# A change to a kernel

A Trainium2 kernel in raw Bass. Each change is traced through the code before it is run; then its result is given, and at the end why.

## The inputs

From the reference program:

~~~python
D_MODEL = 1024
BATCH = 1
SEQ = 512
DEPTH = 1
N_MEM = 256
D_MIX = D_MODEL
D_HYENA = D_MIX // 2
HYENA_GROUPS = 8
HYENA_ORDER = 2
D_MLSTM = D_MIX - D_HYENA
MLSTM_HEADS = 4
MLSTM_HEAD_DIM = D_MLSTM // MLSTM_HEADS
MLSTM_CHUNK = 64
FILTER_BANDS = 16
FILTER_EMB = 1 + 2 * FILTER_BANDS
FILTER_HIDDEN = 64
FILTER_DIRS = 2
FILTER_CH = HYENA_ORDER * FILTER_DIRS * D_HYENA
FILTER_OUT_SCALE = 0.05
DECAY_TARGET = 1e-2
SHORT_DECAY_PCT = 0.3
LONG_DECAY_PCT = 1.5
XATTN_HEADS = 4
XATTN_HEAD_DIM = D_MODEL // XATTN_HEADS
D_FF = 4 * D_MODEL
EPS = 1e-6
HY_COLS = (HYENA_ORDER + 1) * D_HYENA
ML_QK_COLS = 2 * D_MLSTM
ML_GATE_COLS = 4 * MLSTM_HEADS
D_IN_PROJ = HY_COLS + ML_QK_COLS + 2 * D_MLSTM + ML_GATE_COLS
CHUNK = 64
CONV_WIDTH = D_MODEL
CONV_GROUPS = 16
CONV_K = 3
LRU_WIDTH = D_MODEL
LRU_HEADS = 16
LRU_HEAD_DIM = LRU_WIDTH // LRU_HEADS
LRU_CONV_K = 4
LRU_C = 8.0
D_FF_2 = ((-(-8 * D_MODEL // 3)) + 255) // 256 * 256
RMS_EPS = 1e-6
def setup_inputs(seed=0):
    out = dict(first_inputs(seed))
    for name, value in second_inputs(seed + 1).items():
        if name != "x":
            out[name + "_2"] = value
    return out
def setup_inputs(seed=0):
    import zlib
    import numpy as np
    out = dict(_drawn_inputs(seed))
    spreads = {}
    factors = {'hy_filt_freq1': 8.0,
     'hy_filt_freq2': 8.0,
     'hy_norm_g': 4.124,
     'ml_conv_b': 4.245,
     'ml_norm_g': 3.862,
     'norm_x_g': 8.0,
     'norm_mem_g': 8.0,
     'norm_ff_g': 2.793,
     'lru_ba_2': 24.096,
     'lru_bx_2': 8.0,
     'gate_bias_2': 8.0,
     'ln2_g_2': 4.804}
    for name, (base, spread) in spreads.items():
        noise = np.random.default_rng([zlib.crc32(name.encode()), seed]).standard_normal(out[name].shape)
        drawn = base * np.exp(spread * noise) if base else spread * noise
        out[name] = jnp.asarray(drawn.astype(out[name].dtype))
    for name, factor in factors.items():
        out[name] = (out[name] * factor).astype(out[name].dtype)
    return out
~~~

## The kernel

This version passes the check below. Parts that the changes do not touch are left out, as marked.

~~~python
import math
from contextlib import ExitStack
import numpy as np
import concourse.bass as bass
from concourse import mybir
F32 = mybir.dt.float32
F32R = mybir.dt.float32r
ALU = mybir.AluOpType
ACT = mybir.ActivationFunctionType
AX = mybir.AxisListType
P = 128
T = 512
TT = T // P
HALF = T // 2
D = 1024
KT = D // P
MEM = 256
EPS = 1e-6
RING = 4
STRIP = 8 * P
N_VO, N_SPEC, N_GATE, N_QK, N_Z, N_HY = 8, 2, 1, 8, 12, 3
N_KV, N_SQ, N_FF, N_IN, N_MG, N_FFN = 16, 8, 64, 48, 32, 68
# ... lines 23 to 33 left out
S_MG = S_IN + N_IN
S_WO2 = S_MG + N_MG
S_FFN = S_WO2 + N_SQ
# ... lines 37 to 41 left out
E_GATE = 0
# ... lines 43 to 45 left out
E_WQ = E_WOUT + N_SQ
E_XO = E_WQ + N_SQ
E_FF = E_XO + N_SQ
E_IN = E_FF + N_FF
E_MG = E_IN
E_WO2 = E_MG + N_MG
E_FFN = E_WO2 + N_SQ
# ... lines 53 to 69 left out
KB = 1024
# ... lines 71 to 78 left out
    def add(self, ins):
        ins.then_inc(self.sem, 1)
        self.n += 1
    def sync(self):
        self.eng.wait_ge(self.sem, self.off + self.n)
    def loop(self, times, per):
        return _ChainLoop(self, times, per)
class _ChainLoop:
    def __init__(self, chain, times, per):
        self.chain, self.times, self.per = chain, times, per
    def __enter__(self):
        self.cm = self.chain.eng.Fori(0, self.times)
        i = self.cm.__enter__()
        self.n0, self.off0 = self.chain.n, self.chain.off
        self.chain.off = self.off0 + i * self.per
        return i
    def __exit__(self, *exc):
        c = self.chain
        if exc[0] is None:
            assert c.n - self.n0 == self.per, (c.n - self.n0, self.per)
        c.off = self.off0
        c.n = self.n0 + self.per * self.times
        return self.cm.__exit__(*exc)
def build(nc, A, out):
    ctx = ExitStack()
    with ctx:
        def at(name, cols, offset, dt=F32):
            return nc.alloc_sbuf_tensor_at("m_" + name, [P, cols], dt, offset=SBUF0 + offset)
        def sem(name):
            return ctx.enter_context(nc.semaphore(name))
        raw = at("raw", RING * STRIP, 0)
        w_lo = at("w_lo", RING * STRIP, 0, F32R)
        w_hi = at("w_hi", RING * STRIP, 16 * KB, F32R)
# ... lines 112 to 119 stand in the diff
        taps = [at("taps0", 16 * T // 2, 32 * KB, F32R), at("taps1", 12 * T, 96 * KB, F32R),
                at("taps2", 8 * T, 136 * KB + 128, F32R), at("taps3", 2 * T, 188 * KB + 128, F32R),
                at("taps4", 2 * T, 192 * KB + 3584, F32R)]
        w3 = at("w3", 2 * T, 152 * KB + 128)
        decay = at("decay", TT * T, 156 * KB + 128)
        sd_a = at("sd_a", 2 * T, 164 * KB + 128)
        damp = [sd_a, at("odd0", 2 * T, 168 * KB + 128), at("odd1", 2 * T, 176 * KB + 128),
                at("even0", 2 * T, 180 * KB + 128)]
        hid = at("hid", T, 172 * KB + 128)
        hneg = at("hneg", T, 174 * KB + 128)
        feat = at("feat", T + 192, 176 * KB + 128)
        red = at("red", T, 179 * KB + 128)
        xs = at("xs", 2 * T, 184 * KB + 128)
        gate_sum = at("gate_sum", 2 * T, 184 * KB + 128)
        Hc = at("Hc", 2 * TT * T, 152 * KB + 128)
        Hs = at("Hs", 2 * TT * T, 168 * KB + 128)
        far_hi = at("far_hi", STRIP, 72 * KB, F32R)
        far_lo = at("far_lo", STRIP, 76 * KB, F32R)
        near_hi = at("near_hi", STRIP, 88 * KB, F32R)
        near_lo = at("near_lo", STRIP, 92 * KB, F32R)
        kept_hi, kept_lo = {FAR: far_hi, NEAR_KEPT: near_hi}, {FAR: far_lo, NEAR_KEPT: near_lo}
        TM = at("TM", 16 * T, 96 * KB)
        VX = at("VX", 4 * TT * (P + 1), 128 * KB)
        QK = at("QK", 8 * T, 136 * KB + 128)
        cbuf = at("cbuf", 2 * T, 188 * KB + 128)
        ctmp = at("ctmp", T, 46 * KB)
        pbuf = at("pbuf", T + 2, 192 * KB + 5632)
        W = at("W", 2 * 10 * P, 32 * KB)
        gM = at("gM", 2 * T, 42 * KB)
        gF = at("gF", 2 * T, 32 * KB)
        gA = at("gA", 2 * T, 36 * KB)
        gE = at("gE", 2 * T, 108 * KB)
        gX = at("gX", 2 * T, 112 * KB)
        gY = at("gY", 2 * T, 116 * KB)
        spread = [at("spread0", T, 112 * KB), at("spread1", T, 114 * KB)]
        g_kept = nc.dram_tensor("g_kept", (4, 2 * T), F32, kind="Internal").ap()
        ZH = at("ZH", TT * T, 136 * KB + 128, F32R)
        ZL = at("ZL", TT * T, 144 * KB + 128, F32R)
        QH = [at("QH0", 4 * T, 96 * KB, F32R), at("QH1", 4 * T, 128 * KB, F32R)]
# ... lines 159 to 187 stand in the diff
        yA = at("yA", T, 38 * KB)
        a_sq = at("a_sq", T, 40 * KB)
        l_root = at("l_root", T, 42 * KB)
        e0 = at("e0", T, 192 * KB + 3584)
        e1 = at("e1", T, 192 * KB + 5632)
        small = 192 * KB
        const = at("const", NCOL + 4 * P, small + 256)
        sums = at("sums", 16, small + 256 + (NCOL + 4 * P) * 4)
        ident = const[:, NCOL:NCOL + P]
        ones = const[:, NCOL + P:NCOL + 2 * P]
        tri = [const[:, NCOL + 2 * P:NCOL + 3 * P], const[:, NCOL + 3 * P:NCOL + 4 * P]]
        rstd = at("rstd", T, small + 7712)
        s0 = at("s0", T, small + 9760)
        s1 = at("s1", T, small + 11808)
        ex = [s0, s1, at("ex2", T, 116 * KB), at("ex3", T, 118 * KB)]
        acc = at("acc", T, small + 13856)
        misc = at("misc", 80, small + 15904)
        def col(name, k=0, rows=P):
            return const[0:rows, COL[name] + k:COL[name] + k + 1]
        def dcol(name, k):
            return const[:, bass.ds(k + COL[name], 1)]
        ps = ctx.enter_context(nc.psum_tensor("ps", [P, 8, T], F32))
        def tile(buf, k):
            return buf[:, k * T:(k + 1) * T]
        def tap_pair(half, k):
            n = k * 2 + half
            at0 = (0, 4, 10, 14, 15, 16)
            home = next(i for i in range(5) if n < at0[i + 1])
            return taps[home][:, (n - at0[home]) * 2 * T:(n - at0[home] + 1) * 2 * T]
        def tap(kind, half, k):
            return tap_pair(half, k)[:, kind * T:(kind + 1) * T]
        def dtile(buf, k):
            return buf[:, bass.ds(k * T, T)]
        def f(ap):
            return ap.bitcast(F32)
# ... lines 223 to 239 left out
        dchain = sem("dchain")
# ... lines 241 to 330 left out
        hidden = sem("hidden")
# ... lines 332 to 350 left out
        mg_ready = sem("mg_ready")
# ... lines 352 to 362 left out
        def tokens_of(part):
            return slice(part * HALF, (part + 1) * HALF)
        def last_half(part):
            return tile(h, KT - 1)[:, tokens_of(part)]
# ... lines 367 to 385 left out
        def in_order(buf, q, half):
            at0 = q * T + half * HALF
            return buf[:, at0:at0 + HALF].rearrange("p (i s) -> p i s", s=2)
        def dealt(b, half):
            part = ps[:, b, T - 1:HALF - 1:-1] if half else ps[:, b, 0:HALF]
# ... lines 391 to 397 left out
        def _(sp):
# ... lines 399 to 424 left out
            for part in range(2):
                for k in range(0, KT, 2):
                    sp.wait_ge(y_final, part * KT + k + 1)
                    sp.dma_start(out[k, :, tokens_of(part)], tile(h, k)[:, tokens_of(part)]).then_inc(stored, 16)
            sp.wait_ge(stored, 32 * KT)
        @block.gpsimd
        def _(pool):
            def low(slot):
                for part in range(2):
                    c = slice(slot * STRIP + part * (STRIP // 2), slot * STRIP + (part + 1) * (STRIP // 2))
                    nc.gpsimd.tensor_tensor(w_lo[:, c], raw[:, c], f(w_hi[:, c]), ALU.subtract).then_inc(lo_ready, 1)
            def kept_low(n):
                pool.wait_ge(hi_ready, n + 1)
                for part in range(2):
                    k = slice(part * (STRIP // 2), (part + 1) * (STRIP // 2))
                    c = slice(n % RING * STRIP + k.start, n % RING * STRIP + k.stop)
                    nc.gpsimd.tensor_tensor(kept_lo[n][:, k], raw[:, c], f(kept_hi[n][:, k]), ALU.subtract
# ... lines 442 to 452 left out
            def memory_low(part):
                c = slice(part * 4 * MEM, (part + 1) * 4 * MEM)
                pool.wait_ge(mem_high, 4 * part + 4)
                nc.gpsimd.tensor_tensor(NL[:, c], memf[:, c], f(NH[:, c]), ALU.subtract).then_inc(mem_ready, 1)
            def gate_sums(k):
# ... lines 458 to 461 left out
                nc.gpsimd.tensor_tensor(second, first, second, ALU.subtract).then_inc(gates_two, 1)
            def product_low(o, j):
                pool.wait_ge(q_hi, o * (TT - 1) + j + 1)
                b = (j % 2) * 2
                nc.gpsimd.tensor_tensor(QL[:, 2 * j * T:(2 * j + 2) * T], qs[:, b * T:(b + 2) * T],
                                        f(QH[j // 2][:, b * T:(b + 2) * T]), ALU.subtract).then_inc(p_ready, 1)
            for part in range(2):
                pool.wait_ge(hi_first, part + 1)
                c = slice(part * T, (part + 1) * T)
                nc.gpsimd.tensor_tensor(w_lo[:, c], raw[:, c], f(w_hi[:, c]), ALU.subtract).then_inc(lo_ready, 1)
# ... lines 472 to 493 left out
        def _(pe):
            def three(dst, slot, k, xh, xl, first, last):
                return three_of(dst, w_hi, w_lo, slot * KT + k, xh, xl, first, last)
# ... lines 497 to 501 left out
            def strip(n, slot, bank, xh, xl, kt=KT, taken=None, needs=None, counts=None, width=T):
                pe.wait_ge(lo_ready, (n + 1) * 2)
                if taken is not None:
                    pe.wait_ge(evac, taken)
                if needs is not None:
                    pe.wait_ge(*needs)
                for k in range(kt):
                    if counts is not None:
                        pe.wait_ge(counts[0], counts[1] + (k + 1))
                    mm = three(ps[:, bank, 0:width], slot, k, xh[:, k * width:(k + 1) * width],
                               xl[:, k * width:(k + 1) * width], k == 0, k == kt - 1)
                mm.then_inc(pe_done, 1)
            def square(s_first, e_first, xh, xl, ready=None, second=None):
                for u in range(N_SQ):
                    strip(s_first + u, (s_first + u) % RING, u % 4, xh, xl, taken=e_first + u - 3,
                          counts=ready if u == 0 else None)
                    if u == 0 and second is not None:
                        norm(second)
            def norm(n):
                pe.wait_ge(norm_sum, n)
                pe.matmul(ps[:, 7, :], ones, acc[:], start=True, stop=True).then_inc(norm_all, 1)
# ... lines 523 to 574 left out
            def x_columns():
                pe.wait_ge(ld_blocks, 16)
                pe.wait_ge(norm_sum, 1)
                for tt in range(TT):
                    mm = pe.matmul(ps[:, 6, tt:tt + 1], acc[:, tt * P:(tt + 1) * P], ones[:, 0:1], start=True, stop=True)
# ... lines 580 to 592 left out
            for g in range(8):
                part, o, kt = spec_of(g)
# ... lines 595 to 604 left out
                for odd in range(2):
                    if part == 0 and kt == 0:
                        pe.wait_ge(f_pair, UNITS if o else 2 * odd + 2)
                    for k in range(2):
                        u = 4 * o + 2 * odd + k
                        mm = three(ps[:, spec_bank(g, odd), :], n % RING, kt * 4 + odd * 2 + k, tap(part, 0, u),
                                   tap(part, 1, u), k == 0, k == 1)
                    mm.then_inc(pe_done if odd and g % 4 == 3 else spec_mid, 1)
                if g == 1:
                    pe.wait_ge(vo_kept, N_VO)
                    pe.matmul(ps[:, 5, :], ones, acc[:], start=True, stop=True).then_inc(norm_all, 1)
            pe.wait_ge(spec_out, 6)
            strip(S_GATE, S_GATE % RING, 2, XH, XL)
            for u in range(N_QK):
                strip(S_QK + u, (S_QK + u) % RING, (u + 3) % 4, XH, XL,
                      taken=E_GATE + u - 2 if u >= 3 else None, needs=(spec_out, 8) if u == 1 else None)
            def transposed(bank, b):
                for tt in range(TT):
                    c = slice(b * T + tt // 2 * HALF + tt % 2, b * T + (tt // 2 + 1) * HALF, 2)
# ... lines 624 to 632 left out
            def blocks(first, end):
                for b in range(first, end):
# ... lines 635 to 641 left out
                    mm = three(ps[:, 3 - m % 2, :], n % RING, k, tile(XH, k), tile(XL, k), k == 0, k == KT - 1)
# ... lines 643 to 692 left out
            def keys(i):
# ... lines 694 to 703 left out
                for k in range(KT):
                    c = slice(k * MEM, (k + 1) * MEM)
                    mm = three(ps[:, K_BANKS[i], 0:MEM], n % RING, k, NH[:, c], NL[:, c],
# ... lines 707 to 806 left out
            def wout_part(u, ks):
                for k in ks:
                    mm = three(ps[:, u % 4, :], (S_WOUT + u) % RING, k, tile(XH, k), tile(XL if k >= 4 else YM, k),
# ... lines 810 to 829 left out
            def query(u):
                strip(S_WQ + u, (S_WQ + u) % RING, (0, 1, 2, 3, 0, 1, 0, 1)[u], YH, YL,
                      taken=E_WQ + (-3, -2, -1, 0, 1, 2, 5, 6)[u], counts=(x_ready, KT) if u == 0 else None)
# ... lines 833 to 854 left out
            def attended(hd):
# ... lines 856 to 858 left out
                for dt in range(2):
                    for mt in range(2):
                        c = mt * D + (2 * hd + dt) * P
                        mm = pe.matmul(ps[:, 4 + dt, :], V[:, c:c + P], tile(PT, hd % 2 * 2 + mt),
                                       start=(mt == 0), stop=(mt == 1))
                    mm.then_inc(s_o, 1)
            def attended_out(u, ks):
# ... lines 866 to 873 left out
                for k in ks:
                    if u < 3:
                        pe.wait_ge(o_pair, k + 1)
                    mm = three(ps[:, (0, 1, 6, 7)[u % 4], :], (S_XO + u) % RING, k, tile(XH, k), tile(OL, k),
# ... lines 878 to 911 left out
            def ff_up(c, i):
                for u in range(4):
                    first = isinstance(c, int) and i == 0 and u == 0
                    strip(c * 16 + i * 4 + (S_FF + u), (S_FF + u) % RING, u, YH, YL,
                          taken=c * 16 + i * 4 + (E_FF + u - 3), counts=(x_ready, 2 * KT) if first else None)
                    if first:
                        norm(3)
            def ff_down(c):
                with pe.Fori(0, 2) as i:
                    for u in range(4):
                        strip(c * 16 + i * 4 + (S_FF + 8 + u), (S_FF + u) % RING, u, FH, FL,
                              taken=c * 16 + i * 4 + (E_FF + 8 + u - 3), counts=(hidden, c * 8) if u == 0 else None)
# ... lines 924 to 928 left out
                    ff_up(c, i)
                ff_down(c)
            def in_turn(i):
                for v in range(2):
                    mt = i * 2 + v
                    first = isinstance(mt, int) and mt == 0
                    for w in range(5):
                        n = v * 6 + w
                        if first:
                            taken, needs = E_IN + w - 3 if w < 4 else None, None
                        else:
                            taken, needs = None, (in_free[w], mt)
                        strip(i * 12 + (S_IN + n), (S_IN + n) % RING, w, XH, XL, taken=taken, needs=needs,
                              counts=(x_ready, 3 * KT) if first and w == 0 else None)
                        if first and w == 0:
                            norm(4)
                            pe.matmul(ps[:, 6, :], ones, e0[:], start=True, stop=True).then_inc(norm_two, 1)
                    n = v * 6 + 5
                    pe.wait_ge(lo_ready, (i * 12 + (S_IN + n + 1)) * 2)
                    pe.wait_ge(u_pair, mt + 1)
                    if not first:
                        pe.wait_ge(gates_free, mt)
                    for g in range(2):
                        mm = three(ps[:, 5 + g, :], (S_IN + n) % RING, g, uH[:], uL[:], True, True)
                    mm.then_inc(pe_done, 1)
            in_turn(0)
            with pe.Fori(1, 4) as i:
                in_turn(i)
            for w in range(4):
                pe.wait_ge(in_free[w], KT)
            with pe.Fori(0, KT) as m:
                for u, (xh, xl) in enumerate(((XH, XL), (AH, AL), (XH, XL), (BH, BL))):
                    strip(m * 4 + (S_MG + u), (S_MG + u) % RING, u, xh, xl, taken=m * 4 + (E_MG + u - 3),
                          needs={1: (a_ready, KT), 3: (b_ready, KT)}.get(u))
            square(S_WO2, E_WO2, YH, YL, (mg_ready, 0))
            s, e, done = S_FFN, E_FFN, 0
            for size in FFN_CHUNKS:
                if done == 0:
                    for u in range(4):
                        strip(s + u, (s + u) % RING, u, XH, XL, taken=e + u - 3,
                              counts=(x_ready, 4 * KT) if u == 0 else None)
                        if u == 0:
                            norm(5)
                with pe.Fori(0 if done else 1, size // 2) as i:
                    for u in range(4):
                        strip(i * 4 + (s + u), (s + u) % RING, u, XH, XL, taken=i * 4 + (e + u - 3))
                s, e = s + 2 * size, e + 2 * size
# ... lines 976 to 986 stand in the diff
                    pe.wait_ge(summed, 32 + KT - 1)
                pe.wait_ge(half_sq, part + 1)
                for c in (2 * part, 2 * part + 1):
                    tokens = slice(c * P, (c + 1) * P)
                    pe.matmul(ps[:, 7, c:c + 1], acc[:, tokens], ones[:, 0:1], start=True, stop=False)
                    mm = pe.matmul(ps[:, 7, c:c + 1], s1[:, tokens], ones[:, 0:1], start=False, stop=True)
                mm.then_inc(half_cols, 1)
            def half_rows_of(part):
                pe.wait_ge(half_diag, part + 1)
                pe.matmul(ps[:, 5 + part, 0:HALF], ones, e0[:, tokens_of(part)], start=True, stop=True
                          ).then_inc(half_rows, 1)
            n = s + KT - 1
            pe.wait_ge(lo_ready, (n + 1) * 2)
# ... lines 1000 to 1007 stand in the diff
            half_rows_of(0)
            half_columns(1)
            half_rows_of(1)
        @block.scalar
        def _(act):
            def high(n, slot, count):
                act.wait_ge(landed[slot], count * 16)
                c = slice(slot * STRIP, (slot + 1) * STRIP)
                if n in kept_hi:
                    act.wait_ge(pe_done, S_HY)
                    act.activation(kept_hi[n][:], raw[:, c], ACT.Copy).then_inc(hi_ready, 1)
                    return
                act.activation(w_hi[:, c], raw[:, c], ACT.Copy).then_inc(hi_ready, 1)
            def ahead(n):
                m = n + 3
                if m < N_STRIPS:
                    high(m, m % RING, m // RING + 1)
            def ahead_in(turn, per, n):
                m = n + 3
                high(None, m % RING, turn * (per // RING) + (m // RING + 1))
            def root(n, dst=rstd):
                act.wait_ge(norm_inv, n + 1)
                c = slice(0, MEM if n == 0 else T)
                act.activation(dst[:, c], s0[:, c], ACT.Sqrt).then_inc(norm_rstd, 1)
            def squares(first, times):
                with act.Fori(0, times) as i:
                    for u in range(4):
                        ahead_in(i, 4, first + u)
            def tiles_out(r, s, e, gain, dh, first=0, second=None):
                for u in range(KT):
                    if u >= first and s + u + 3 < N_STRIPS:
# ... lines 1039 to 1044 left out
                    act.activation((s0, s1)[u % 2][:], tile(h, u), ACT.Square).then_inc(squared, 1)
# ... lines 1046 to 1124 left out
            def spectrum(g):
                part, o, kt = spec_of(g)
# ... lines 1127 to 1129 left out
                act.activation(tile((Hc, Hs)[part], o * TT + kt), ps[:, spec_bank(g, 0), :], ACT.Copy, scale=1.0 / T
# ... lines 1131 to 1240 left out
            def values_out(side):
                act.wait_ge(pe_done, V_STRIPS[4 * side + 3] + 1)
                for mt in range(2):
                    act.activation(V[:, mt * D + side * T:mt * D + (side + 1) * T], ps[:, 2 * side + mt, :], ACT.Copy
# ... lines 1245 to 1332 left out
            act.dma_start(x_res[:].rearrange("p (k t) -> p k t", k=KT), A["x"].rearrange("k p t -> p k t")
# ... lines 1334 to 1343 left out
            tiles_out(0, S_WOUT, E_WOUT, lambda k: col("x_g", k), YH, first=1)
# ... lines 1345 to 1377 left out
            tiles_out(1, S_XO, E_XO, lambda k: col("ff_g", k), YH, first=1)
# ... lines 1379 to 1385 left out
            def lru_turn(mt):
                n = S_IN + mt * 6
                if mt == 0:
                    ahead(n)
                    root(4)
                    root(5, acc)
                ahead(n + 1)
                act.wait_ge(in_free[0], mt + 1)
                act.activation(xtap[:], pX[:, 3:T + 3], ACT.Identity, bias=col("cbb", mt), scale=col("cb3", mt)
# ... lines 1395 to 1397 left out
                act.activation(uH[:], t2[1][:], ACT.Copy).then_inc(u_high, 1)
                act.wait_ge(a_in, mt + 1)
                act.activation(atap[:], pA[:, 2:T + 2], ACT.Copy, scale=col("ca2", mt)).then_inc(a_tap, 1)
                ahead(n + 3)
                act.wait_ge(a_full, mt + 1)
                act.activation(tile(AH, mt), yA[:], ACT.Copy).then_inc(a_high, 1)
                ahead(n + 4)
                act.wait_ge(pe_done, n + 6)
                act.activation(t2[6][:], ps[:, 5, :], ACT.Sigmoid, bias=col("ba", mt)).then_inc(achain, 1)
                act.activation(t2[7][:], ps[:, 6, :], ACT.Sigmoid, bias=col("bx", mt)).then_inc(gates_free, 1)
                ahead(n + 5)
                act.wait_ge(gates_free, mt + 1)
                act.activation(t2[8][:], t2[6][:], ACT.Exp, scale=col("rate", mt)).then_inc(lru_a, 1)
                act.activation(t2[10][:], t2[6][:], ACT.Tanh, scale=col("rate", 8 + mt)).then_inc(achain, 1)
                act.wait_ge(lru_a, mt + 1)
                act.activation(a_sq[:], t2[8][:], ACT.Square).then_inc(lru_e, 1)
# ... lines 1414 to 1418 left out
                act.activation(t2[5][:], t2[4][:], ACT.Gelu_apprx_tanh).then_inc(gelu_out, 1)
            for mt in range(KT):
                lru_turn(mt)
            with act.Fori(0, KT) as m:
                for u in range(4):
                    ahead_in(m, 4, S_MG + u)
                    if u % 2 == 0:
                        act.wait_ge(mg_in, m * 2 + (u // 2 + 1))
                        act.activation((s0, s1)[u // 2][:], (s0, s1)[u // 2][:], ACT.Sigmoid).then_inc(mg_sig, 1)
            tiles_out(3, S_WO2, E_WO2, lambda k: col("ln2_g", k), XH)
            root(6)
            s, e = S_FFN, E_FFN
            for n, size in enumerate(FFN_CHUNKS):
                with act.Fori(0, size // 2) as i:
                    for u in range(4):
                        ahead_in(i, 4, s + u)
                        if u % 2 == 0:
                            b = t2[u // 2]
                            act.wait_ge(evac, i * 4 + (e + u + 1))
                            act.activation(b[:], b[:], ACT.Silu).then_inc(act_out, 1)
                s, e = s + 2 * size, e + 2 * size + 8
# ... lines 1440 to 1442 left out
            for u in range(KT - 1):
# ... lines 1444 to 1448 left out
                act.activation((s0, s1)[u % 2][:], tile(h, u), ACT.Square).then_inc(squared, 1)
            act.activation(misc[:, 16:17], ones[:, 0:1], ACT.Sqrt).then_inc(achain, 1)
            act.wait_ge(summed, 32 + KT - 2)
            def half_square(part):
                act.wait_ge(half_sum, part + 1)
                act.activation(s1[:, tokens_of(part)], last_half(part), ACT.Square).then_inc(half_sq, 1)
# ... lines 1455 to 1462 left out
            for part in range(2):
                for k in range(1, KT, 2):
                    act.wait_ge(y_final, part * KT + k + 1)
                    act.dma_start(out[k, :, tokens_of(part)], tile(h, k)[:, tokens_of(part)]).then_inc(stored, 16)
        @block.vector
        def _(dve):
            ch = Chain(dve, dchain)
            def split(dh, dl, src, scale, done, n_done=1):
                ch.add(dve.tensor_scalar(dh, src, scale, None, ALU.mult))
                ch.sync()
                dve.scalar_tensor_tensor(dl, src, scale, f(dh), ALU.mult, ALU.subtract).then_inc(done, 1)
            def norm_start(n):
                dve.wait_ge(norm_all, n + 1)
                ch.add(dve.tensor_scalar(s1[:], ps[:, 7, :], 1.0 / D, EPS, ALU.mult, ALU.add))
                ch.sync()
                dve.reciprocal(s0[:], s1[:]).then_inc(norm_inv, 1)
# ... lines 1479 to 1481 left out
            def add_squares(src, to=acc):
                ch.add(dve.tensor_tensor(s1[:], src, src, ALU.mult))
                ch.sync()
                ch.add(dve.tensor_tensor(to[:], to[:], s1[:], ALU.add))
# ... lines 1486 to 1490 left out
            def argument(n):
                dve.wait_ge(f_hid, n + 1)
                rows_ = slice(0, (64, P)[n])
                a, r = s0[rows_, :], s1[rows_, :]
# ... lines 1495 to 1500 left out
                ch.add(dve.tensor_scalar(r, r, MAGIC, None, ALU.subtract))
# ... lines 1502 to 1508 left out
            def x_low(k):
                dve.wait_ge(f_xh, k + 1)
                dve.scalar_tensor_tensor(tile(XL, k), tile(x_in, k), col("mix_g", k), f(tile(XH, k)),
                                         ALU.mult, ALU.subtract).then_inc(x_ready, 1)
# ... lines 1513 to 1520 left out
            def unit_low(q):
                dve.wait_ge(f_hi, q + 1)
                dve.tensor_tensor(tap_pair(1, q), damp[q % 4][:], f(tap_pair(0, q)), ALU.subtract).then_inc(f_pair, 1)
# ... lines 1524 to 1538 left out
            dve.tensor_tensor(acc[:], sqx[:, 0:T], sqx[:, T:2 * T], ALU.add).then_inc(norm_sum, 1)
            dve.wait_ge(x_cols, 1)
            ch.add(dve.tensor_scalar(misc[:, 68:72], ps[:, 6, 0:TT], 1.0 / D, EPS, ALU.mult, ALU.add))
# ... lines 1542 to 1555 left out
            dve.tensor_scalar(s1[:, 0:MEM], ps[:, 0, 0:MEM], 1.0 / D, EPS, ALU.mult, ALU.add).then_inc(n_read, 1)
            unit_low(UNITS - 1)
            dve.wait_ge(n_read, 1)
            dve.reciprocal(s0[:, MEM:2 * MEM], s1[:, 0:MEM]).then_inc(norm_inv, 1)
# ... lines 1560 to 1564 left out
            def combined(g):
                part, o, kt = spec_of(g)
                buf = (Hc, Hs)[part]
                low, high, odd = tile(buf, o * TT + kt), tile(buf, o * TT + 2 + kt), ps[:, spec_bank(g, 1), :]
# ... lines 1569 to 1573 left out
                if part:
                    ch.add(dve.scalar_tensor_tensor(high, odd, 1.0 / T, low, ALU.mult, ALU.subtract))
# ... lines 1576 to 1580 left out
            dve.tensor_scalar(s1[:], ps[:, 5, :], 1.0 / D, EPS, ALU.mult, ALU.add).then_inc(n_read, 1)
# ... lines 1582 to 1584 left out
            dve.reciprocal(xs[:, T:2 * T], s1[:]).then_inc(norm_inv, 1)
# ... lines 1586 to 1594 left out
            def qk_convolved(u):
# ... lines 1596 to 1602 left out
                ch.add(dve.scalar_tensor_tensor(s1[:], pbuf[:, 0:T], col("qc0", u), s0[:], ALU.mult, ALU.add))
                ch.sync()
                dve.wait_ge(qk_free, u + 1)
                dve.scalar_tensor_tensor(cbuf[:, (u % 2) * T:(u % 2 + 1) * T], pbuf[:, 2:T + 2], col("qc2", u), s1[:],
# ... lines 1607 to 1631 left out
            ch.add(dve.scalar_tensor_tensor(gY[g, :], gF[g, :], 0.0, gX[g, :], ALU.min, ALU.subtract))
# ... lines 1633 to 1636 left out
            ch.add(dve.tensor_tensor(gA[g, :], gA[g, :], gF[g, :], ALU.subtract))
# ... lines 1638 to 1654 left out
            def z_tapped(m):
# ... lines 1656 to 1662 left out
                ch.add(dve.scalar_tensor_tensor(cbuf[:, 0:HALF], pbuf[:, 2:HALF + 2], col("tc2", m),
                                                cbuf[:, T:T + HALF], ALU.mult, ALU.add))
                dve.scalar_tensor_tensor(cbuf[:, HALF:T], pbuf[:, T + 1:HALF + 1:-1], col("tc2", m),
                                         cbuf[:, 2 * T - 1:T + HALF - 1:-1], ALU.mult, ALU.add).then_inc(z_conv, 1)
# ... lines 1667 to 1684 left out
            def outputs(unit):
# ... lines 1686 to 1697 left out
                if d == 0:
                    r = inv.rearrange("p (a c) -> p a c", c=1).to_broadcast([P, TT, P])
                    ins = dve.tensor_tensor(acc[:].rearrange("p (a c) -> p a c", a=TT), num[:, :, 0:P], r, ALU.mult)
                else:
                    for tt in range(TT):
                        c = slice(tt * P, (tt + 1) * P)
                        ins = dve.scalar_tensor_tensor(acc[:, c], num[:, tt, 0:P], misc[:, 72 + tt:73 + tt], acc[:, c],
# ... lines 1705 to 1714 left out
                dve.tensor_tensor(o, o, acc[:], ALU.mult).then_inc(m_o, 1)
# ... lines 1716 to 1723 left out
            def z_lows_of(first, count):
                for i in range(first, first + count):
                    dve.wait_ge(z_high, i + 1)
                    k, half = divmod(i, 2)
                    dve.tensor_tensor(v3(tile(ZL, i)), tview(0, k + 2 * half), v3(f(tile(ZH, i))), ALU.subtract
# ... lines 1729 to 1742 left out
            def z_lows(k):
                dve.wait_ge(z_high, 4 + k + 1)
                high, low = (buf[:, 2 * k * T:(2 * k + 2) * T].rearrange("p (a c) -> p a c", a=2) for buf in (ZH, ZL))
                dve.tensor_tensor(low, ps[:, 4 + 2 * k:6 + 2 * k, :], f(high), ALU.subtract).then_inc(z_ready, 1)
# ... lines 1747 to 1754 left out
            def mlstm_lows(qs_):
                for q in qs_:
                    dve.wait_ge(y_back, q + 1)
                    dve.wait_ge(mix_hi, q + 1)
                    dve.scalar_tensor_tensor(tile(XL, 4 + q), ps[:, (0, 1, 4, 5)[q], :], col("ml_g", q), f(tile(XH, 4 + q)),
                                             ALU.mult, ALU.subtract).then_inc(mixed, 1)
            ta = s0[:]
            for o in range(2):
                for j in range(TT):
# ... lines 1764 to 1774 left out
                    ch.add(dve.tensor_tensor(s1[:], zs, hs, ALU.mult))
# ... lines 1776 to 1784 left out
                    ch.add(dve.tensor_tensor(q_c, zc, s1[:], ALU.subtract))
# ... lines 1786 to 1795 left out
                for part in range(2):
                    dve.wait_ge(q_last, 2 * o + part + 1)
                    dve.tensor_tensor(tile(QL, 6 + part), ps[:, last_banks[o][part], :], f(tile(QH[1], 2 + part)),
                                      ALU.subtract).then_inc(p_last, 1)
# ... lines 1800 to 1806 left out
                for k in range(2):
                    even, odd = ps[:, 4 + 2 * k, :], ps[:, 5 + 2 * k, :]
                    ch.sync()
                    if o == 0:
                        both, diff = v3(tile(gate_sum, k)), tview(4, 2 + k)
                        ch.add(dve.tensor_tensor(v3(s0[:]), v3(even), diff, ALU.mult))
                        ch.add(dve.tensor_tensor(v3(s1[:]), v3(odd), diff, ALU.mult))
# ... lines 1814 to 1817 left out
                        ch.add(dve.tensor_tensor(even, even, s1[:], ALU.add))
# ... lines 1819 to 1825 left out
                    ch.add(dve.tensor_tensor(odd, tile(ftmp, k), odd, ALU.subtract))
# ... lines 1827 to 1854 left out
            for q in range(4):
# ... lines 1856 to 1858 left out
                for half in range(2):
                    ins = dve.scalar_tensor_tensor(in_order(YM, q, half), dealt(b, half), col("hy_g", q),
                                                   f(in_order(XH, q, half)), ALU.mult, ALU.subtract)
# ... lines 1862 to 1865 left out
            def add_square(r, u):
                dve.wait_ge(squared, 8 * r + u + 1)
                x = (s0, s1)[u % 2]
                if u:
                    dve.wait_ge(summed, 8 * r + u)
                    dve.tensor_tensor(acc[:], acc[:], x[:], ALU.add).then_inc(summed, 1)
                else:
                    dve.tensor_copy(acc[:], x[:]).then_inc(summed, 1)
            def residual(r, first_s, first_e, gain, dh, dl, src=h, banks=(0, 1, 2, 3)):
                ch.sync()
                for u in range(KT):
# ... lines 1877 to 1880 left out
                    dve.scalar_tensor_tensor(tile(dl, u), tile(h, u), gain(u), f(tile(dh, u)), ALU.mult, ALU.subtract
# ... lines 1882 to 1886 left out
            residual(0, S_WOUT, E_WOUT, lambda k: col("x_g", k), YH, YL, x_res)
# ... lines 1888 to 1902 left out
            def outputs_pair(hd):
                for dt in range(2):
                    k = 2 * hd + dt
                    dve.wait_ge(s_o, k + 1)
                    split(tile(XH, k), tile(OL, k), ps[:, 4 + dt, :], 1.0, o_pair)
# ... lines 1908 to 1938 left out
            residual(1, S_XO, E_XO, lambda k: col("ff_g", k), YH, YL, banks=(0, 1, 6, 7))
# ... lines 1940 to 1943 left out
            def hidden_chunk(c):
                with ch.loop(2, 8) as i:
                    for u in range(4):
# ... lines 1947 to 1950 left out
                        ch.add(dve.tensor_tensor(s1[:], s0[:], s0[:], ALU.mult))
                        ch.sync()
                        split(FH[:, bass.ds(i * (4 * T) + u * T, T)], FL[:, bass.ds(i * (4 * T) + u * T, T)], s1[:],
                              1.0, hidden)
                        dve.wait_ge(hidden, c * 8 + i * 4 + (u + 1))
# ... lines 1956 to 1990 left out
            for u in range(KT):
# ... lines 1992 to 1996 left out
                dve.scalar_tensor_tensor(tile(XL, u), tile(h, u), col("gain2", u), f(tile(XH, u)),
                                         ALU.mult, ALU.subtract).then_inc(x_ready, 1)
# ... lines 1999 to 2009 left out
            ch.add(dve.tensor_scalar(s1[:], ps[:, 7, :], EPS / D, EPS * EPS, ALU.mult, ALU.add))
            ch.sync()
            dve.wait_ge(norm_two, 1)
            ch.add(dve.scalar_tensor_tensor(acc[:], ps[:, 6, :], 1.0 / D, s1[:], ALU.mult, ALU.add))
            ch.sync()
            dve.reciprocal(s0[:], acc[:]).then_inc(norm_inv, 1)
            ch.add(dve.memset(pX[:, 0:3], 0.0))
            ch.add(dve.memset(pA[:, 0:2], 0.0))
# ... lines 2018 to 2022 left out
            for mt in range(KT):
# ... lines 2024 to 2028 left out
                dve.tensor_tensor(pX[:, 3:T + 3], ps[:, 0, :], rstd[:], ALU.mult).then_inc(in_free[0], 1)
                dve.wait_ge(in_free[0], mt + 1)
                dve.wait_ge(x_tap, mt + 1)
                ch.add(conv_step(t2[2], pX[:, 2:T + 2], "cb2", xtap))
                ch.add(conv_step(t2[0], pX[:, 1:T + 1], "cb1", t2[2]))
                conv_step(t2[1], pX[:, 0:T], "cb0", t2[0]).then_inc(u_full, 1)
                dve.wait_ge(pe_done, n + 2)
                dve.tensor_tensor(t2[3][:], ps[:, 1, :], rsq[:], ALU.mult).then_inc(in_free[1], 1)
                dve.wait_ge(u_full, mt + 1)
                dve.wait_ge(u_high, mt + 1)
                dve.tensor_tensor(uL[:], t2[1][:], f(uH[:]), ALU.subtract).then_inc(u_pair, 1)
                dve.wait_ge(pe_done, n + 3)
                dve.wait_ge(in_free[1], mt + 1)
                dve.tensor_tensor(pA[:, 2:T + 2], ps[:, 2, :], t2[3][:], ALU.mult).then_inc(a_in, 1)
# ... lines 2043 to 2045 left out
                ch.add(conv_step(s1, pA[:, 1:T + 1], "ca1", atap))
                ch.add(conv_step(t2[9], pA[:, 0:T], "ca0", s1))
# ... lines 2048 to 2051 left out
                dve.tensor_tensor(yA[:], e0[:], t2[9][:], ALU.mult).then_inc(a_full, 1)
# ... lines 2053 to 2055 left out
                ch.add(dve.scalar_tensor_tensor(tile(h, mt), tile(h, mt), col("fin_g", mt), acc[:],
                                                ALU.mult, ALU.mult))
                dve.wait_ge(a_high, mt + 1)
                dve.tensor_tensor(tile(AL, mt), yA[:], f(tile(AH, mt)), ALU.subtract).then_inc(a_ready, 1)
                dve.wait_ge(pe_done, n + 5)
                dve.tensor_tensor(t2[4][:], ps[:, 4, :], rstd[:], ALU.mult).then_inc(in_free[4], 1)
                dve.wait_ge(gates_free, mt + 1)
                ch.add(dve.tensor_tensor(t2[7][:], t2[7][:], t2[1][:], ALU.mult))
                dve.wait_ge(lru_e, mt + 1)
                ch.sync()
                dve.scalar_tensor_tensor(s0[:], a_sq[:], 1.0, t2[10][:], ALU.add, ALU.mult).then_inc(lru_q, 1)
                dve.wait_ge(lru_r, mt + 1)
                ch.add(dve.tensor_tensor(t2[7][:], t2[7][:], l_root[:], ALU.mult))
                ch.sync()
                ch.add(dve.tensor_tensor_scan(s0[:], t2[8][:], t2[7][:], 0.0, ALU.mult, ALU.add))
                ch.sync()
                dve.wait_ge(gelu_out, mt + 1)
                ch.add(dve.tensor_tensor(t2[7][:], s0[:], t2[5][:], ALU.mult))
                ch.sync()
                split(tile(BH, mt), tile(BL, mt), t2[7][:], 1.0, b_ready)
                dve.wait_ge(a_ready, mt + 1)
                dve.wait_ge(b_ready, mt + 1)
            with ch.loop(KT, 3) as mt:
                for u in range(4):
                    buf = (s0, s1)[u // 2]
                    dve.wait_ge(pe_done, mt * 4 + (S_MG + u + 1))
                    if u % 2 == 0:
                        dve.tensor_tensor(buf[:], ps[:, u, :], rstd[:], ALU.mult).then_inc(evac, 1)
                        dve.wait_ge(evac, mt * 4 + (E_MG + u + 1))
                        dve.tensor_scalar(buf[:], buf[:], dcol(("gba", "gbb")[u // 2], mt), None, ALU.add
                                          ).then_inc(mg_in, 1)
                    else:
                        dve.wait_ge(mg_sig, mt * 2 + (u // 2 + 1))
                        dve.tensor_tensor((e0, e1)[u // 2][:], ps[:, u, :], buf[:], ALU.mult).then_inc(evac, 1)
                dve.wait_ge(evac, mt * 4 + (E_MG + 4))
                ch.add(dve.tensor_tensor(acc[:], e0[:], e1[:], ALU.add))
                ch.sync()
                to = bass.ds(mt * T, T)
                ch.add(dve.tensor_scalar(YH[:, to], acc[:], 1.0, None, ALU.mult))
                ch.sync()
                ch.add(dve.tensor_tensor(YL[:, to], acc[:], f(YH[:, to]), ALU.subtract))
                ch.sync()
                dve.sem_inc(mg_ready, 1)
            residual(3, S_WO2, E_WO2, lambda k: col("ln2_g", k), XH, XL)
            norm(5, 6)
            s, e, done = S_FFN, E_FFN, 0
            for size in FFN_CHUNKS:
                with ch.loop(size // 2, 4) as i:
                    for u in range(4):
                        dve.wait_ge(pe_done, i * 4 + (s + u + 1))
                        if u % 2 == 0:
                            dve.tensor_tensor(t2[u // 2][:], ps[:, u, :], rstd[:], ALU.mult).then_inc(evac, 1)
                            continue
                        dve.tensor_tensor(s0[:], ps[:, u, :], rstd[:], ALU.mult).then_inc(evac, 1)
                        dve.wait_ge(evac, i * 4 + (e + u + 1))
                        dve.wait_ge(act_out, i * 2 + (done + u // 2 + 1))
# ... lines 2112 to 2118 stand in the diff
                if not last:
                    with dve.Fori(0, 2) as i:
                        for u in range(4):
                            hm = h[:, bass.ds(i * (4 * T) + u * T, T)]
                            dve.wait_ge(pe_done, i * 4 + (s + u + 1))
                            dve.tensor_tensor(hm, hm, ps[:, u, :], ALU.add).then_inc(evac, 1)
                    s, e = s + 8, e + 8
            for u in range(KT - 1):
                dve.wait_ge(pe_done, s + u + 1)
                dve.tensor_tensor(tile(h, u), tile(h, u), ps[:, u % 4, :], ALU.add).then_inc(evac, 1)
                if u:
                    add_square(4, u - 1)
            add_square(4, KT - 2)
            def half_add(part):
                dve.wait_ge(half_out, part + 1)
                dve.tensor_tensor(last_half(part), last_half(part), ps[:, 4 - part, 0:HALF], ALU.add
                                  ).then_inc(half_sum, 1)
            def half_inverse(part):
                c = slice(2 * part, 2 * part + 2)
                dve.wait_ge(half_cols, part + 1)
                ch.add(dve.tensor_scalar(misc[:, c], ps[:, 7, c], 1.0 / D, EPS, ALU.mult, ALU.add))
                ch.sync()
                dve.reciprocal(misc[:, 4 + 2 * part:6 + 2 * part], misc[:, c]).then_inc(half_inv, 1)
            def half_diagonal(part):
                dve.wait_ge(half_root, part + 1)
                for c in (2 * part, 2 * part + 1):
                    ins = dve.tensor_scalar(e0[:, c * P:(c + 1) * P], ident, misc[:, 8 + c:9 + c], None, ALU.mult)
                    if c % 2:
                        ins.then_inc(half_diag, 1)
                    else:
                        ch.add(ins)
            def half_final(part, tiles):
                dve.wait_ge(half_rows, part + 1)
                for k in tiles:
                    x = tile(h, k)[:, tokens_of(part)]
                    dve.scalar_tensor_tensor(x, x, col("fin2_g", k), ps[:, 5 + part, 0:HALF], ALU.mult, ALU.mult
# ... lines 2155 to 2165 left out
def _tables():
    i = np.arange(P)
    near = (HALF - 1 - 2 * i, HALF - 2 - 2 * i)
    lags = (2 * i, HALF + 2 * i, 1 + 2 * i, HALF + 1 + 2 * i)
# ... lines 2170 to 2188 left out
def kernel(**inputs):
# ... lines 2190 to 2194 left out
    def strips(w, kt=8):
# ... lines 2196 to 2205 left out
    gates = np.zeros((D, P), np.float32)
    for at, g in ((0, 1), (32, 3), (64, 0), (96, 2)):
# ... lines 2208 to 2214 left out
    for c in range(4):
        parts += [strips(x["ff_w1"][:, c * D:(c + 1) * D]), strips(x["ff_w2"][c * D:(c + 1) * D])]
    b_a, c_a, x_a, x_b, g_b, ga, gb = [strips(x["w_in_2"][:, i * D:(i + 1) * D]) for i in range(7)]
# ... lines 2218 to 2228 left out
    at = 0
    for size in FFN_CHUNKS:
        parts.append(both[at:at + size].reshape(-1, P, STRIP))
        parts.append(strips(x["w_ffn_down_2"][at * P:(at + size) * P]))
        at += size
# ... lines 2234 to 2285 left out
    return np.ascontiguousarray(y.reshape(D, T).T).reshape(1, T, D)
~~~

## The check

Each version is built for the chip and then run in the instruction-level simulator with its race detector on. The run must end, and the outputs must be finite and agree with the reference within bounds. A version can fail by a data race, a semaphore race, a deadlock, NaN or inf, wrong values, a read of memory that it has not written, or a refusal by the build. The simulator fills memory that was never written with NaN and refuses most reads of bytes that still belong to an earlier tile.

## Change 1, to the kernel above

~~~diff
--- before.py
+++ after.py
@@ -112,8 +112,8 @@
         h = at("h", KT * T, 96 * KB)
         XH = at("XH", KT * T, 64 * KB, F32R)
         XL = at("XL", KT * T, 80 * KB, F32R)
-        YH = at("YH", KT * T, 160 * KB, F32R)
-        YL = at("YL", KT * T, 176 * KB, F32R)
+        YH = at("YH", KT * T, 160 * KB + 64, F32R)
+        YL = at("YL", KT * T, 176 * KB + 256, F32R)
         YM = at("YM", 4 * T, 32 * KB, F32R)
         x_in = at("x_in", KT * T, 136 * KB + 128)
         sqx = at("sqx", KT * T, 96 * KB)
@@ -159,29 +159,31 @@
         QL = at("QL", 8 * T, 32 * KB, F32R)
         skip = at("skip", 2 * T, 120 * KB)
         qs = at("qs", 4 * T, 64 * KB)
-        x_res = at("x_res", KT * T, 136 * KB)
+        x_res = at("x_res", KT * T, 136 * KB + 64)
         ftmp = at("ftmp", 2 * T, 188 * KB + 128)
         memf = at("memf", KT * MEM, 56 * KB)
         mem_sq = at("mem_sq", KT * MEM, 48 * KB)
         NH = at("NH", KT * MEM, 48 * KB, F32R)
         NL = at("NL", KT * MEM, 56 * KB, F32R)
         K = at("K", KT * MEM, 80 * KB)
-        V = at("V", 2 * D, 152 * KB)
+        V = at("V", 2 * D, 152 * KB + 64)
         OL = at("OL", KT * T, 48 * KB, F32R)
         Q = at("Q", KT * T, 136 * KB)
         PR = at("PR", 2 * TT * MEM, 112 * KB)
         PT = at("PT", 4 * T, 120 * KB)
-        FH = at("FH", 8 * T, 112 * KB, F32R)
-        FL = at("FL", 8 * T, 128 * KB, F32R)
-        AH = at("AH", KT * T, 48 * KB, F32R)
-        AL = at("AL", KT * T, 112 * KB, F32R)
-        BH = at("BH", KT * T, 128 * KB, F32R)
-        BL = at("BL", KT * T, 144 * KB, F32R)
-        uH = at("uH", T, 160 * KB, F32R)
-        uL = at("uL", T, 162 * KB, F32R)
-        pX = at("pX", T + 3, 164 * KB)
-        pA = at("pA", T + 2, 167 * KB)
-        t2 = [at(f"t2_{i}", T, (170 + 2 * i) * KB) for i in range(11)]
+        FH = at("FH", 8 * T, 112 * KB + 32, F32R)
+        FL = at("FL", 8 * T, 128 * KB + 384, F32R)
+        GH = at("GH", 8 * T, 112 * KB + 448, F32R)
+        GL = at("GL", 8 * T, 128 * KB + 704, F32R)
+        AH = at("AH", KT * T, 47 * KB + 320, F32R)
+        AL = at("AL", KT * T, 112 * KB + 96, F32R)
+        BH = at("BH", KT * T, 128 * KB + 160, F32R)
+        BL = at("BL", KT * T, 144 * KB + 224, F32R)
+        uH = at("uH", T, 160 * KB + 256, F32R)
+        uL = at("uL", T, 162 * KB + 256, F32R)
+        pX = at("pX", T + 3, 164 * KB + 256)
+        pA = at("pA", T + 2, 167 * KB + 256)
+        t2 = [at(f"t2_{i}", T, (170 + 2 * i) * KB + 256) for i in range(11)]
         rsq = at("rsq", T, 32 * KB)
         xtap = at("xtap", T, 34 * KB)
         atap = at("atap", T, 36 * KB)
@@ -976,11 +978,11 @@
                 if size != FFN_CHUNKS[-1]:
                     with pe.Fori(0, 2) as i:
                         for u in range(4):
-                            strip(i * 4 + (s + u), (s + u) % RING, u, FH, FL, kt=size, taken=i * 4 + (e + u - 3),
+                            strip(i * 4 + (s + u), (s + u) % RING, u, GH, GL, kt=size, taken=i * 4 + (e + u - 3),
                                   counts=(hidden, 32 + done) if u == 0 else None)
                     s, e, done = s + 8, e + 8, done + size
             for u in range(KT - 1):
-                strip(s + u, (s + u) % RING, u % 4, FH, FL, kt=size, taken=e + u - 3,
+                strip(s + u, (s + u) % RING, u % 4, GH, GL, kt=size, taken=e + u - 3,
                       counts=(hidden, 32 + done) if u == 0 else None)
             def half_columns(part):
                 if part == 0:
@@ -1000,8 +1002,8 @@
             pe.wait_ge(evac, e + KT - 4)
             for part in range(2):
                 for k in range(size):
-                    mm = three(ps[:, 4 - part, 0:HALF], n % RING, k, tile(FH, k)[:, tokens_of(part)],
-                               tile(FL, k)[:, tokens_of(part)], k == 0, k == size - 1)
+                    mm = three(ps[:, 4 - part, 0:HALF], n % RING, k, tile(GH, k)[:, tokens_of(part)],
+                               tile(GL, k)[:, tokens_of(part)], k == 0, k == size - 1)
                     if part and k == size // 2:
                         half_columns(0)
                 mm.then_inc(half_out, 1)
@@ -2112,7 +2114,7 @@
                         ch.add(dve.tensor_tensor(s1[:], s0[:], t2[u // 2][:], ALU.mult))
                         ch.sync()
                         to = bass.ds(i * (2 * T) + (u // 2) * T, T)
-                        split(FH[:, to], FL[:, to], s1[:], 1.0, hidden)
+                        split(GH[:, to], GL[:, to], s1[:], 1.0, hidden)
                         dve.wait_ge(hidden, i * 2 + (32 + done + u // 2 + 1))
                 s, e, done = s + 2 * size, e + 2 * size, done + size
                 last = size == FFN_CHUNKS[-1]
~~~

### Trace

1. The hunks in order.
 - YH moves from 160K to 160K+64, and YL from 176K to 176K+256.
 - x_res moves to 136K+64 and V to 152K+64.
 - FH moves to 112K+32 and FL to 128K+384. New names GH (112K+448) and GL (128K+704) appear.
 - AH moves to 47K+320, AL to 112K+96, BH to 128K+160 and BL to 144K+224.
 - uH, uL, pX, pA and t2[0..10] each move up 256 bytes.
 - In the second feed-forward block, the PE reads and the DVE `split` use GH/GL in place of FH/FL. No semaphore, PSUM bank or index changes.

2. Sizes. `KT * T` is 4096 columns of 4 bytes, so 16 KB. T alone is 2 KB.
 - YH covers 160K+64 to 176K+64. YL covers 176K+256 to 192K+256.
 - x_res covers 136K+64 to 152K+64. V has 2·1024 columns, so 8 KB: 152K+64 to 160K+64.
 - FH ends at 128K+32, FL at 144K+384, GH at 128K+448, GL at 144K+704.
 - AH covers 47K+320 to 63K+320. AL ends at 128K+96, BH at 144K+160, BL at 160K+224.
 - uH covers 160K+256 to 162K+256, and uL runs to 164K+256. pX has 515 columns, to 166K+268. pA runs from 167K+256 to 169K+264. t2_10 ends at 192K+256.

3. Does anything run into `const`? It starts at `small + 256`, which is 192K+256. YL and t2_10 both end exactly there, so neither touches it.

4. x_res, V and YH chain: x_res ends where V starts (152K+64), and V ends where YH starts (160K+64). VX has 4·4·129·4 = 8256 bytes, from 128K to 136K+64, so it ends where x_res starts. Q stays at 136K to 152K, below V. V slice j still touches only Hc tiles j-1 and j, because Hc starts at 152K+128. These moves add no new partner.

5. FH and FL in the first feed-forward. FH ends 352 bytes below FL. FL tile 7 now reaches 144K+384, which enters Q tile 4. Q was read by PE score matmuls that precede the S_XO strips, and the Trainium skill states that MATMULs start and complete in program order. The DVE waits on `pe_done` for later strips before it writes FL. That use is closed.

6. GH and GL, the new names. Writer: `split(GH[:, to], GL[:, to], s1[:], 1.0, hidden)`. Readers: `strip(..., GH, GL, kt=size, ..., counts=(hidden, 32 + done))` and the final `tile(GH, k)`/`tile(GL, k)`. All three uses were renamed together, so each read finds its bytes written under that name. The range is bounded as follows: 22 tiles of D_FF_2 give 44 up strips, and 68 - 44 = 24 leaves three chunks of 8 down strips. The chunk sizes themselves are not printed. GH and GL keep FH's 8·T size. GH ends 256 bytes below GL. Old contents there are AL, BH and the first tile of BL, whose last PE reads are in the merge, before WO2.

7. AH now starts at 47K+320. In the same phase l_root covers 42K to 44K, and the others there (rsq, xtap, atap, yA, a_sq) lie lower. ctmp (46K to 48K), taps0 and QL belong to the first half, long finished. AH ends below XH at 64K. AL, BH and BL are separated by 64-byte gaps. uH starts 32 bytes above BL's end, so the LRU loop itself sees no overlap.

8. The merge phase holds BL and YH live together. Question: does BL's end pass YH's start? BL ends at 160K+224 and YH starts at 160K+64. They share 160 bytes. In BL that is tile 7 (158K+224 to 160K+224), columns 472 to 511. In YH it is tile 0, columns 0 to 39. In the old layout BL ended at exactly 160K and YH began at exactly 160K.

9. Who uses both. PE: `with pe.Fori(0, KT) as m`, where u = 3 is `strip(..., BH, BL)`, reading all eight BL tiles on every m from 0 to 7. DVE, at the end of each mt: `ch.add(dve.tensor_scalar(YH[:, to], acc[:], 1.0, None, ALU.mult))` with `to = bass.ds(mt * T, T)`. At mt = 0 this writes YH tile 0, so it overwrites the tail of BL tile 7 while seven more passes still need it.

10. Is there an order between that write and PE's reads?
 - m = 0: DVE reaches the write after `pe_done` for u = 3 and `evac >= E_MG + 4`, so the first BL read is finished. That pair is ordered.
 - m = 1, u = 3: PE waits `taken = 4 + E_MG + 3 - 3 = E_MG + 4`. DVE reaches that count with the mt = 0, u = 3 product, before the `e0 + e1` add and before the YH write. The wait therefore does not cover the write.
 - The other wait at that strip, `b_ready` at KT, was met before the merge. `lo_ready` for strip S_MG+7 comes from ACT's `ahead_in(m=1, u=0)`, issued before ACT waits for `mg_in` of m = 1. ACT's last DVE wait before it is `mg_in >= 2`, raised in DVE's mt = 0, u = 2 step, earlier than the YH write. Pool's low half follows only that ACT copy.
 - `mg_ready`, incremented after YL, is waited on only by `square(S_WO2, ...)`, after the loop.
 So PE's m = 1 read of BL tile 7 and DVE's mt = 0 write of YH tile 0 are unordered.

11. Middle and last trips: m = 2, u = 3 waits `E_MG + 8`, which DVE gives after mt = 0's write and its `ch.sync()`. The read is then ordered but takes YH data as BL data in 40 token columns. m = 7 does the same. The values are finite and slightly wrong, because BL is only the low part of the B operand.

12. Remaining merge neighbours: YH tile 0 also covers the start of uH, and later YH/YL tiles cover uL, pX, pA and t2, whose LRU contents are all read for the last time in the LRU loop. During FFN the t2 buffers overlie YL, but YL was read by WO2, whose strips PE completed earlier. No second fault appears.

13. Weighing. The BL tail overlap is certain from the addresses. Its earliest effect is an unordered write and read between DVE (mt = 0) and PE (m = 1), which a race detector should report before any output comparison. On a chip, wrong values from the overwritten low part would be the follow-on. The forecast is a data race.

Verdict before the run: it fails with a data race (chance of passing: 3 in 100).

### Result

The version failed with a data race.

~~~text
RaceCondition: Single-core race (core 0)
READ(m_BL_124) without proper synchronization with prior op WRITE(m_YH_55) which is DVE instruction #909, but this READ is only synchronized with DVE instructions through #907.
Prior Instruction I-9075 : DVE TensorScalarPtr out=[dt.float32r@m_YH_55_set:R[DVE_tmp_9073][[4096, 128], [1, 512]]] in=[dt.float32@m_acc_155_set:[[512, 128], [1, 512]], 1] op0=AluOpType.mult reverse0=False op1=AluOpType.bypass reverse1=False apply_transpose=False is_tensor_scalar_addr=False is_scalar_tensor_tensor=False is_tensor_tensor_scan=False negate_second_output=False  update:S[dchain]++1
Current Instruction I-4393 :  PE Matmult out=[dt.float32@ps_set+1536:[[4096, 128], [1, 512]]] in=[dt.float32r@m_BL_124_set+3584:[[4096, 128], [1, 512]], dt.float32r@m_w_hi_51_set+1920:[[4096, 128], [1, 128]]] start_tensor_calc=False stop_tensor_calc=False tile_size=(128, 128) tile_position=(0, 0) 
~~~

## Trying a fix

Steps 8 to 10 found it: the message's `m_BL` read at column 3584 is `BL` tile 7, in PSUM bank 3 for u = 3; DVE #909 is the `YH` write, beyond #907. `YH` must start at 160K+224 or later and end by 176K+256, where `YL` starts.

~~~diff
--- before.py
+++ after.py
@@ -113,5 +113,5 @@
         XH = at("XH", KT * T, 64 * KB, F32R)
         XL = at("XL", KT * T, 80 * KB, F32R)
-        YH = at("YH", KT * T, 160 * KB + 64, F32R)
+        YH = at("YH", KT * T, 160 * KB + 224, F32R)
         YL = at("YL", KT * T, 176 * KB + 256, F32R)
         YM = at("YM", 4 * T, 32 * KB, F32R)
~~~

`YH` now covers 160K+224 to 176K+224: it starts where `BL` ends and stops 32 bytes below `YL`. `V` ends at 160K+64, so that side stays clear. The new risk is that `YH` tiles reach slightly further into older `Hc`, `Hs`, `uH` and t2 bytes; those uses are finished before the later stages write `YH`. No count changes. A fault hidden behind the race, such as `FL` reaching into `Q`, remains possible but unlikely. Chance of passing: 88 in 100.

The patched version passed the check.

The run confirms that the race is gone and that no other fault shows in the simulator; the patched version was not run on a chip. The patch cures the fault and gives up only the start of `YH` at 160K+64. "`YH` must start at 160K+224 or later" is too strong: `AL`, `BH` and `BL` at 112K+64, 128K+64 and 144K+64 would also meet without overlap. That earlier uses "are finished" rests partly on left-out lines.

## Why change 1 failed

The rule comes from the code: a wait met by the product's increment of `evac` does not cover later DVE instructions. Before the change the two buffers shared no byte, so the loop needed no such order.

A chip would be harmed: the bytes are shared, and from m = 2 PE reads overwritten `BL` whatever the timing (not run).

The trace in hindsight. The forecast was right, for the right cause; steps 8 to 10 decided it. The patched version moves only `YH`, which bears out the overlap as the fault.

Step 11 is false in "slightly wrong, because BL is only the low part": the overwriting `YH` data is the merged value of `acc` at full size, put in place of a small residual, so the low-part argument does not bound the error.

Step 12 is false in "During FFN the t2 buffers overlie YL": the FFN uses t2[0] and t2[1], 170K+256 to 174K+256, which lie inside `YH` (160K+64 to 176K+64 in the failing version).

Step 5's order of `Q` reads and `FL` writes, and step 10's claims about Pool and `mg_ready`, rested partly on left-out lines.

To carry over. When fixed SBUF offsets move by different amounts, recompute each end against the next start for buffers live at the same time, especially pairs that used to abut exactly. For any overlap, check that the last read of the old contents is ordered before the overlapping write; a read ordered after that write is no race, but on a chip it takes the new bytes.
